# A change to a kernel

A Trainium2 kernel in raw Bass. Each change is traced through the code before it is run; then its result is given, and at the end why.

## The inputs

From the reference program:

~~~python
D_MODEL = 1024
BATCH = 1
SEQ = 256
DEPTH = 2
HEAD_DIM = 64
NA_HEADS = 8
DIFF_HEADS = 4
GQA_Q_HEADS = 8
GQA_KV_HEADS = 2
BRANCH_WIDTH = 512
N_BRANCHES = 3
D_FF = 2816
GRID_W = 64
NA_WIN_ROWS = 8
NA_WIN_COLS = 16
WINDOW = 128
BLOCK = 128
T5_BUCKETS = 32
T5_MAX_DIST = 128
T5_HEADS = DIFF_HEADS + GQA_Q_HEADS
NEG_INF = -1e30
EPS = 1e-6
PROJ_SPLITS = (
    NA_HEADS * HEAD_DIM, NA_HEADS * HEAD_DIM, NA_HEADS * HEAD_DIM,
    DIFF_HEADS * 2 * HEAD_DIM, DIFF_HEADS * 2 * HEAD_DIM, DIFF_HEADS * 2 * HEAD_DIM,
    GQA_Q_HEADS * HEAD_DIM, GQA_KV_HEADS * HEAD_DIM, GQA_KV_HEADS * HEAD_DIM,
)
W_IN_COLS = sum(PROJ_SPLITS)
PROJ_OFFSETS = tuple(sum(PROJ_SPLITS[:i + 1]) for i in range(len(PROJ_SPLITS) - 1))
DEPTH_2 = 1
CTX_LEN = 256
ATTN_HEADS = 8
ATTN_KV_HEADS = 2
GQA_GROUP = ATTN_HEADS // ATTN_KV_HEADS
RET_HEADS = 4
RET_QK_DIM = 64
RET_V_DIM = 128
ATTN_WIDTH = ATTN_HEADS * HEAD_DIM
RET_WIDTH = RET_HEADS * RET_V_DIM
PROJ_DIM = sum(PROJ_SIZES)
def setup_inputs(seed=0):
    out = dict(first_inputs(seed))
    for name, value in second_inputs(seed + 1).items():
        if name != "x":
            out[name + "_2"] = value
    return out
def setup_inputs(seed=0):
    import zlib
    import numpy as np
    out = dict(_drawn_inputs(seed))
    spreads = {}
    factors = {'b_gate': 8.0,
     'na_rpb': 3.671,
     'diff_subln_g': 3.543,
     'gqa_sink': 8.0,
     'b_ada_2': 5.007,
     'norm1_g_2': 3.627,
     'attn_q_norm_2': 8.0,
     'attn_k_norm_2': 8.0,
     'ret_gn_g_2': 5.542,
     'ret_gn_b_2': 8.0,
     'norm2_g_2': 3.077,
     'moe_b_grp_2': 8.0,
     'moe_b_exp_2': 7.673}
    for name, (base, spread) in spreads.items():
        noise = np.random.default_rng([zlib.crc32(name.encode()), seed]).standard_normal(out[name].shape)
        drawn = base * np.exp(spread * noise) if base else spread * noise
        out[name] = jnp.asarray(drawn.astype(out[name].dtype))
    for name, factor in factors.items():
        out[name] = (out[name] * factor).astype(out[name].dtype)
    return out
~~~

## The kernel

This version passes the check below. Parts that the changes do not touch are left out, as marked.

~~~python
import math
from contextlib import ExitStack
import numpy as np
import concourse.bass as bass
from concourse import mybir
ALU = mybir.AluOpType
ACT = mybir.ActivationFunctionType
F32 = mybir.dt.float32
FR = mybir.dt.float32r
U32 = mybir.dt.uint32
I32 = mybir.dt.int32
AX = mybir.AxisListType
P = 128
T = 256
TT = T // P
D = 1024
KD = D // P
# ... lines 18 to 30 left out
QUAD = 4
BLOCKS = -(-((T * TOP_K + EXPERTS * (SLOTS - 1)) // SLOTS) // QUAD) * QUAD
COMMON = EXPERTS
FIXED = QUAD
FAR, FAR_STEP = float(EXPERTS * SLOTS), float(T)
OFF = 16384.0
ZONE = 4 * (2304 + 22 * 256 + 12 * 256 + 16 * 256 + 3072 + 4608 + 2048 + 1024)
RAW = 6
# ... lines 39 to 45 stand in the diff
for _name, _n in (("ident", P), ("anti", P), ("na_mask", 64), ("rope_cos", T), ("rope_sin", T),
                  ("rope_turn", P), ("head_ones", P), ("distance", 2 * T), ("iota8", 8),
                  ("lam_init", 2), ("ada_sum", 2), ("bucket", 512), ("window", 512)):
    CONST[_name] = (_at, _n)
    _at += _n
CONST_N = _at
CONST_KEPT = CONST_N - 1024
CONST_MOE = CONST_N
# ... lines 54 to 60 left out
def constants():
# ... lines 62 to 73 left out
    row, col = (t // 64).astype(np.float32), (t % 64).astype(np.float32)
    angle = np.concatenate([freqs[:, None] * row[None], freqs[:, None] * col[None]], 0).astype(np.float32)
# ... lines 76 to 153 left out
def stream_plan():
# ... lines 155 to 180 left out
    for pair in range(BLOCKS // 2):
        for kind in ("moe_gate", "moe_up", "moe_down"):
            plan.extend((kind, 2 * pair + e, j, 0) for j in range(2) for e in range(2))
# ... lines 184 to 199 left out
def build(nc, I, out):
    ctx = ExitStack()
    with ctx:
        def sb(name, shape, dt=F32):
            return ctx.enter_context(nc.sbuf_tensor(name, shape, dt))
        def ev(name):
            return ctx.enter_context(nc.semaphore(name))
        ps = ctx.enter_context(nc.psum_tensor("ps", [P, 8, 512], F32))
        with nc.sbuf_tensor("ring_over", [P, RING_OVER, LONG], F32) as ring_over:
            pass
        W = sb("W", [P, RAW, PIECE])
        WH = sb("WH", [P, PAIRS, PIECE], FR)
# ... lines 212 to 217 stand in the diff
        C = sb("C", [P, CONST_KEPT])
        ones = sb("ones", [P, P])
        vec = sb("vec", [P, 256])
        eps = sb("eps", [P, 1])
        eps_sq = sb("eps_sq", [P, 1])
        nm = sb("nm", [P, 4, 2])
        mx = sb("mx", [P, 4, 2])
        sm = sb("sm", [P, 4, 2])
# ... lines 226 to 231 left out
        bgh = sb("bgh", [P, 48])
        table = sb("table", [32, 12])
        dec = sb("dec", [P, 8])
        dect = sb("dect", [P, 8])
        lf = sb("lf", [P, 8])
        lf256 = sb("lf256", [P, 8])
        MOD = sb("MOD", [P, 48, 2])
# ... lines 239 to 244 stand in the diff
        lrow = sb("lrow", [1, 40])
        fold = sb("fold", [P, 40])
        LGE = sb("LGE", [P, TT, 40])
        rtok = sb("rtok", [P, TT])
        shift_of = sb("shift_of", [P, KD])
        rt = sb("rt", [P, 16, 32])
        ri = sb("ri", [P, 4, 8], U32)
# ... lines 252 to 258 left out
        with nc.sbuf_tensor("hl_place", [P, LONG], F32) as hl_place:
            pass
        hl = sb("hl", [P, KD, T], FR)
        def zone(*wanted):
            with ExitStack() as place_of:
                return [place_of.enter_context(nc.sbuf_tensor(*w)) for w in wanted]
# ... lines 265 to 274 left out
        hT = zone(("gap", [P, ZONE // 4], F32), ("hT", [P, KD, T], F32))[1]
        h2h, h2l, XT, turned_place, Sel, Sel_a, SelW, SelW_a, SelT, sgE, hidE, hidT, yS, \
            place, slot, blocks, scan, first, ring_zone = zone(
            ("h2h", [P, TT, D], FR), ("h2l", [P, TT, D], FR), ("XT", [P, KD, QUAD * SLOTS], F32),
            ("turned_place", [P, LONG], F32),
            ("Sel", [P, TT, 2 * P], FR), ("Sel_a", [P, TT, 2 * P], F32), ("SelW", [P, 2, TT, P], F32),
            ("SelW_a", [P, TT, P], F32), ("SelT", [P, 2, T], F32),
            ("sgE", [P, 512], F32), ("hidE", [P, 512], F32), ("hidT", [P, HIDDEN, P], F32), ("yS", [P, D], F32),
            ("place", [P, TT, EXPERTS], F32), ("slot", [P, 3, TT, EXPERTS], F32), ("blocks", [P, EXPERTS], F32),
            ("scan", [P, 2, 2 * EXPERTS], F32), ("first", [P, EXPERTS], F32),
            ("ring_zone", [P, RING_ZONE, LONG], F32))
        flat = lambda a: a.rearrange("p a b -> p (a b)")
        sg, hid_f = S[:, 0:2, :], S[:, 2:4, :]
        xtok = flat(mT[:, :, :]).rearrange("p (a n) -> p a n", a=TT)
        ctok = flat(gT[:, 0:8, :]).rearrange("p (a n) -> p a n", a=TT)
        otok = flat(mT[:, :, :]).rearrange("p (a n) -> p a n", a=TT)
        vrow = PT[:, 0, 0:256].rearrange("p (a n) -> p a n", a=2)
        padt = PT[:, 0, 256:384]
        lamrow = flat(T5[:, :, :])[:, 512:1024]
        lamprod = flat(T5[:, :, :])[:, 1024:1280]
        t5row = flat(T5[:, :, :])[0:12, 0:512]
        bucket = flat(T5[:, :, :])[0:32, 1280:1792]
        ada_row = PT[:, 1, :].rearrange("p (a n) -> p a n", a=2)
        cT = gT[:, 8:16, :]
        nT = flat(T5[:, :, :])[:, 0:2048].rearrange("p (k t) -> p k t", k=KD)
# ... lines 300 to 302 left out
        VR = flat(T5[:, :, :])[:, 0:2048].rearrange("p (a n) -> p a n", a=4)
        VA = flat(V[:, :, :])[:, 0:512].rearrange("p (a n) -> p a n", a=4)
        raw = flat(Z[:, :, :]).rearrange("p (a n) -> p a n", a=6)
        WG = PT[:, 0, :].rearrange("p (k n) -> p k n", k=KD)
        tmpD = flat(mT[:, :, :])[:, 0:512]
# ... lines 308 to 310 left out
            return a[:, j // 2, :].rearrange("p (k m) -> p k m", k=KD)[:, :, at:at + 64]
        def const(name, rows=P):
            at, n = CONST[name]
            return C[0:rows, at:at + n]
        def col(name, k=0):
            return vec[:, VEC[name][0] + k:VEC[name][0] + k + 1]
        def cols(name):
            at, n = VEC[name]
# ... lines 319 to 325 stand in the diff
        t5_rep = nc.dram_tensor("t5_rep", (12, P, 512), F32, kind="Internal").ap()
        def load_na(queue, l):
            for half in range(2):
                first = l * NA_H * NA_SHIFTS * NA_ROW + (1 - half) * P + NA_SHIFTS - 1
                for h in range(NA_H):
                    src = bass.AP(tensor=na_rep.tensor, offset=first + h * NA_SHIFTS * NA_ROW,
                                  ap=[[NA_ROW - 1, NA_SHIFTS], [P, 6], [1, 64]])
                    queue.dma_start(Z[half * 64:half * 64 + 64, h, :].rearrange("p (a n) -> p a n", a=6), src)\
                        .then_inc(r_load, 16)
        mod_scr = nc.dram_tensor("mod_scr", (D,), F32, kind="Internal").ap()
        gate_scr = nc.dram_tensor("gate_scr", (D,), F32, kind="Internal").ap()
# ... lines 337 to 341 left out
        raw_loaded = [ev(f"raw_loaded{i}") for i in range(RAW)]
# ... lines 343 to 409 left out
        ring_loaded = [ev(f"ring_loaded{i}") for i in range(RING)]
        x2_ready = ev("mixed_x_ready")
        lg_ready = ev("logits_ready")
        x_turned = ev("scaled_x_turned")
        lc_ready = ev("logits_copied")
        rtok_ready = ev("row_factor_ready")
        wg_ready = ev("router_scaled")
        lrow_ready = ev("logit_bias_row")
        shift_scr = ev("shift_written")
        shift_load = ev("shift_load")
        gate_scr_written = ev("gate_written")
        gate_load = ev("gate_rows_load")
        x_in_rows = ev("x_in_rows")
        selw_ready = ev("weighted_selection_ready")
        route_a = ev("route_arg")
        route_e = ev("route_exp")
        route = ev("route_ready")
        last_ready = ev("last_results_ready")
        last_norm = ev("last_norm_factor_ready")
        otile = ev("out_tile_ready")
        otile_act = ev("out_tile_of_scalar_ready")
        final_load = ev("final_gain_rows_load")
        square_sums = ev("last_square_sums_ready")
# ... lines 433 to 445 left out
        moe_at = plan.index(("moe_gate", 0, 0, 0))
        rest_at = plan.index(("moe_gate", COMMON, 0, 0))
        def piece_place(i):
            if i < moe_at:
                return W[:, i % RAW, :], raw_loaded[i % RAW], 16 * (i // RAW + 1)
            n = (i - moe_at) % RING
            if n < RING_OVER:
                tile = ring_over[:, n, :]
# ... lines 454 to 460 stand in the diff
                return False
            return n < used + free or (n < used + ahead and split_at[n] - RAW < split_at[max(used - 3, 0)])
        def split_place(n):
            return WH[:, n % PAIRS, :], WL[:, n % PAIRS, :], n - PAIRS
        block = ctx.enter_context(nc.Block())
        def piece_source(kind, key, c, half):
            if kind == "ffn_down":
                w = I["ffn_w_down"][key[0], key[1]]
# ... lines 469 to 474 left out
            elif kind in ("moe_gate", "moe_up"):
                w = I["moe_w_gate_2" if kind == "moe_gate" else "moe_w_up_2"][0, bass.ds(key, 1)]
                return w.rearrange("o (p k) n -> p (o k) n", k=KD)[:, 4 * c:4 * c + 4, :]
            elif kind == "moe_down":
                w = I["moe_w_down_2"][0, bass.ds(key, 1)]
# ... lines 480 to 485 left out
        def _(sp):
# ... lines 487 to 490 left out
            def spread(dst, src, n):
                row = bass.AP(tensor=src.tensor, offset=0, ap=[[0, P], [1, n]])
                sp.dma_start(dst, row).then_inc(loads, 16)
# ... lines 494 to 517 left out
                    sp.dma_start(ada_w[ada_buffer(u)][:, half, :].rearrange("p (k n) -> p k n", k=4),
                                 w[:, 4 * half:4 * half + 4, u * 256:(u + 1) * 256])\
                        .then_inc(ada_loaded[ada_buffer(u)], 16)
            def first_experts(pieces):
                for n in pieces:
                    if n == RING_RAW:
                        sp.wait_ge(pair_used, len(split_at))
                    if n == RING_OVER:
# ... lines 526 to 537 stand in the diff
                    kind, e, c, half = plan[moe_at + n]
# ... lines 539 to 550 stand in the diff
                            load_ada(u)
                    if kind == "w_o" and half == 0 and c % 2 == 0:
                        load_ada(first_ada(key, 1) + c // 2)
                    if plan[i] == ("w_branch", 0, 8, 0):
                        sp.wait_ge(qk_free, NA_H)
                        load_na(sp, 1)
                    back = i - (RING if i >= moe_at else RAW)
                    if back >= 0:
# ... lines 559 to 567 left out
                    if plan[i] == ("w_in2", 0, CHUNK[ORDER[0]], 0):
                        sp.dma_start(moe_const[:, :], I["consts"][:, CONST_MOE:]).then_inc(moe_load, 16)
                        sp.wait_ge(m_ready, KD * DEPTH)
                        sp.dma_start(mod_scr.rearrange("(k p) -> p k", p=P), MOD[:, 24:32, 0], allow_slow_non_contiguous=True)\
# ... lines 572 to 582 left out
            def repeat_rows(scratch, rows, n):
                return bass.AP(tensor=scratch.tensor, offset=0, ap=[[n, rows.shape[0]], [0, rows.shape[1]], [1, n]])
            def load_t5():
                sp.wait_ge(repeated, 32)
                sp.wait_ge(setup, 2)
                src = bass.AP(tensor=t5_rep.tensor, offset=P - 1, ap=[[511, P], [P * 512, 12], [1, 3 * P]])
                sp.dma_start(T5[:, :, :], src).then_inc(t5_load, 16)
            stream(0, RAW)
# ... lines 591 to 594 left out
            stream(RAW, STORE_AT)
            store_bias_rows()
            stream(STORE_AT, REPEAT_AT[0])
            sp.wait_ge(scr, due(scr, 32))
            sp.dma_start(t5_rep, repeat_rows(t5_scr, t5_rep, 512)).then_inc(repeated, 16)
            stream(REPEAT_AT[0], REPEAT_AT[1])
            sp.dma_start(na_rep, repeat_rows(na_scr, na_rep, NA_ROW)).then_inc(repeated, 16)
            stream(REPEAT_AT[1], T5_AT)
            load_t5()
            stream(T5_AT, NA_AT)
            load_na(sp, 0)
# ... lines 606 to 618 stand in the diff
            for j in (0, 2, 1, 3):
                tt, q = j // 2, j % 2
                if tt == 0:
                    sp.wait_ge(otile, due(otile))
                else:
                    sp.wait_ge(otile_act, due(otile_act))
                sp.dma_start(out[0, tt * P:(tt + 1) * P, q * 512:(q + 1) * 512],
                                        otok[:, tt, q * 512:(q + 1) * 512]).then_inc(stored, 16)
            sp.wait_ge(stored, due(stored, 64))
        @block.tensor
        def _(pe):
# ... lines 630 to 704 left out
            def squares_by_strip():
                for k in range(KD):
# ... lines 707 to 709 left out
                    mm(ps[at:at + 32, 0, 0:T], ones[:, 0:32], mT[:, k, :], k < 4, k >= 4,
# ... lines 711 to 719 left out
            def turn_context():
# ... lines 721 to 731 left out
                for k in range(KD):
                    mm(bank[0:1, 0:40], MOD[:, 24 + k, 0:1], WR[:, k, :], k == 0, k == KD - 1,
# ... lines 734 to 981 left out
            def block_sums(bank):
                for k in range(KD):
# ... lines 984 to 986 left out
                    mm(bank[strip:strip + 32, 0:T], ones[:, 0:32], mT[:, k, :], k < 4, False)
# ... lines 988 to 1075 left out
            def group_sums():
                for j in range(2):
                    pe.wait_ge(gn_ready, due(gn_ready))
                    bank = begin()
                    mm(bank[:, 0:512], ones[:, :], mT[:, 2 * j:2 * j + 2, :], True, True, then=work_ready)
                    turns.step()
            def group_squares():
                bank = begin()
                for h in range(4):
                    if h % 2 == 0:
                        pe.wait_ge(sq_ready, due(sq_ready))
                    mm(bank[h * 32:h * 32 + 32, 0:T], ones[:, 0:32], mT[:, 4 + h, :], True, True,
# ... lines 1088 to 1097 left out
            def logits_and_squares(b):
# ... lines 1099 to 1102 left out
                for k in (2 * b, 2 * b + 1):
                    at = k % 2 * 64
                    mm(ps[at:at + 64, 0, 0:T], WG[:, k, :], xT[:, k, :], k < 2, k >= KD - 2,
                       then=lg_ready if k == KD - 1 else None)
                pe.wait_ge(sq_ready, due(sq_ready))
                for k in (2 * b, 2 * b + 1):
                    at = k % 4 * 32
                    mm(squares[at:at + 32, 0:T], ones[:, 0:32], mT[:, k, :], k < 4, k >= 4,
# ... lines 1111 to 1145 left out
            for j in range(4):
                bank = begin()
                for f in range(4):
                    k = (j % 2) * 4 + f
                    ins = nc.tensor.transpose(bank[:, f * P:(f + 1) * P], hT[:, k, (j // 2) * P:(j // 2 + 1) * P], ident)
                ins.then_inc(work_ready, 1)
                turns.step()
            def x_to_rows(bank, then=None):
                tt, q = bank // 2, bank % 2
                for j in range(4):
                    mm(ps[:, bank, j * P:(j + 1) * P], xT[:, 4 * q + j, tt * P:(tt + 1) * P], ident, j == 0, False,
# ... lines 1157 to 1165 left out
            mm(bank[:, 0:2 * n], earlier, flat(chosen[:, :, :]), True, False, then=x_turned)
            mm(bank[:, n:3 * n], ones[:, :], flat(chosen[:, :, :]), False, False)
            mm(bank[:, 2 * n:3 * n], ones[:, :], chosen[:, 0, :], False, True, then=work_ready)
            turns.step()
            def gather(quad):
                if quad == 0:
                    x_to_rows(1)
                    x_to_rows(2, then=x_in_rows)
# ... lines 1174 to 1186 left out
            def turn_selection(pair):
                pe.wait_ge(selw_ready, pair // 2 + 1)
                bank = begin()
                for tt in range(TT):
                    ins = nc.tensor.transpose(bank[:, tt * P:(tt + 1) * P], SelW[:, pair % 2, tt, :], ident)
                ins.then_inc(work_ready, 1)
                return turns.step()
            def scatter(pair, q):
                end = pair + 1 in (COMMON // 2, BLOCKS // 2)
                for tt in (1, 0):
                    mm(ps[:, 2 * tt + q, :], SelT[:, pair % 2, tt * P:(tt + 1) * P], yS[:, q * 512:(q + 1) * 512],
                       False, end, then=rows_ready if end else None)
            def hidden_product(kind, pair, x_idx=None):
                bank = begin()
                for j in range(2):
                    w = [take(kind) for e in range(2)]
                    for i in range(4):
                        k = 4 * j + i
                        for e in range(2):
                            if x_idx is not None and k % 2 + e == 0:
                                dve_did(x_idx - 3 + k // 2)
                            at = (pair % 2 * 2 + e) * SLOTS
# ... lines 1209 to 1219 left out
            def down_product():
# ... lines 1221 to 1224 left out
                for j in range(2):
                    w = [take("moe_down") for e in range(2)]
                    for c in (2 * j, 2 * j + 1):
                        for half in range(2):
                            at = (c % 2) * D + half * 512
# ... lines 1230 to 1235 left out
            def experts(first, last):
                x_idx = gather(first // QUAD)
                y_idx = None
                for pair in range(first // 2, last // 2):
                    more = pair + 1 < last // 2
                    hidden_product("moe_gate", pair, x_idx if pair % 2 == 0 else None)
                    if y_idx is not None and not more:
                        for q in range(2):
                            dve_did(y_idx - 1 + q)
                            scatter(pair - 1, q)
                    h_idx = hidden_product("moe_up", pair)
                    if y_idx is not None and more:
                        dve_did(y_idx - 1)
                        scatter(pair - 1, 0)
                    dve_did(h_idx)
                    t_idx = turn_hidden()
                    if pair == first // 2:
                        turn_selection(pair)
                    if y_idx is not None and more:
                        dve_did(y_idx)
                        scatter(pair - 1, 1)
                    if more and pair % 2 == 1:
                        x_idx = gather(pair // 2 + 1)
                    if more:
                        turn_selection(pair + 1)
# ... lines 1261 to 1271 left out
        def _(act):
# ... lines 1273 to 1278 left out
            def halves(free=0, ahead=PAIRS - 1):
                while may_split(st["split"], st["used"], free, ahead):
                    n = st["split"]
                    i = split_at[n]
                    act.wait_ge(raw_loaded[i % RAW], 16 * (i // RAW + 1))
# ... lines 1284 to 1286 left out
                    nc.scalar.activation(high, W[:, i % RAW, :], ACT.Copy).then_inc(high_ready, 1)
# ... lines 1288 to 1291 left out
            def round_and_square(gain, early=False, mixed=False):
                for b in range(4):
                    act.wait_ge(x_tiles, due(x_tiles))
                    for k in (2 * b, 2 * b + 1):
                        nc.scalar.activation(hh[:, k, :], xT[:, k, :], ACT.Copy, scale=gain(k)).then_inc(norm_h, 1)
# ... lines 1297 to 1304 left out
                for b in range(4):
                    nc.scalar.activation(mT[:, 2 * b:2 * b + 2, :], xT[:, 2 * b:2 * b + 2, :], ACT.Square)\
# ... lines 1307 to 1310 left out
            def root():
                act.wait_ge(sum_ready, due(sum_ready))
                nc.scalar.activation(rs[:, :], ps[:, 1, 0:T], ACT.Sqrt, bias=eps[:, :], scale=1.0 / (32 * D))\
                    .then_inc(rms, 1)
            def split_to(n):
                while st["split"] < n:
                    i = split_at[st["split"]]
                    act.wait_ge(raw_loaded[i % RAW], 16 * (i // RAW + 1))
                    high, _, before = split_place(st["split"])
                    act.wait_ge(pair_used, before + 1)
                    nc.scalar.activation(high, W[:, i % RAW, :], ACT.Copy).then_inc(high_ready, 1)
                    st["split"] += 1
            def context_root():
# ... lines 1324 to 1328 left out
                nc.scalar.activation(rc[:, 0, :], es[:, 0, :], ACT.Sqrt, bias=eps[:, :], scale=1.0 / D)\
# ... lines 1330 to 1336 left out
            def block_squares():
                nc.scalar.activation(rt[:, 2, 1:2], eps[:, :], ACT.Sqrt)
                for b in range(4):
                    act.wait_ge(x_tiles, due(x_tiles))
                    for k in (2 * b, 2 * b + 1):
                        nc.scalar.activation(nT[:, k, :], xT[:, k, :], ACT.Square, scale=col("final_g", k))
                    nc.scalar.activation(mT[:, 2 * b:2 * b + 2, :], xT[:, 2 * b:2 * b + 2, :], ACT.Square)\
                        .then_inc(sq_ready, 1)
                turns.step()
            def block_roots():
                bank = look()
                nc.scalar.activation(rstd[:, :], bank[:, T:2 * T], ACT.Sqrt, bias=eps_sq[:, :], scale=1.0 / (32 * D))\
                    .then_inc(rms, 1)
                nc.scalar.activation(rs[:, :], bank[:, 0:T], ACT.Sqrt, bias=eps[:, :], scale=1.0 / (32 * D))\
                    .then_inc(res_root, 1)
                turns.step()
            def round_modulated():
                for k in range(KD):
                    act.wait_ge(h_plain, due(h_plain))
                    nc.scalar.activation(hh[:, k, :], nT[:, k, :], ACT.Identity, bias=MOD[:, k, 0:1])\
# ... lines 1357 to 1412 left out
            for l in range(DEPTH):
# ... lines 1414 to 1424 left out
                for s in range(MIX_STEPS):
# ... lines 1426 to 1460 left out
                    if j is not None and j >= 16:
                        act.wait_ge(m_ready, due(m_ready))
                        nc.scalar.activation(mix_h[:, j - 16, :], mT[:, j - 16, :], ACT.Copy).then_inc(mix_high, 1)
# ... lines 1464 to 1525 left out
            for j in range(2):
                act.wait_ge(work_free, turns.n - 1 + j)
                nc.scalar.activation(mT[:, 4 + 2 * j:6 + 2 * j, :], mT[:, 2 * j:2 * j + 2, :], ACT.Square).then_inc(sq_ready, 1)
# ... lines 1529 to 1531 left out
            def scaled_x(k):
                nc.scalar.activation(hT[:, k, :], xT[:, k, :], ACT.Copy, scale=G1[:, 2, k:k + 1]).then_inc(h_ready, 1)
            for b in range(4):
                act.wait_ge(x2_ready, b + 1)
                nc.scalar.activation(mT[:, 2 * b:2 * b + 2, :], xT[:, 2 * b:2 * b + 2, :], ACT.Square)\
# ... lines 1537 to 1545 left out
            nc.scalar.activation(rstd_of[:, :], ps[:, 1, 0:TT], ACT.Sqrt, bias=eps[:, :],
                                 scale=1.0 / (32 * D)).then_inc(rms, 1)
# ... lines 1548 to 1556 left out
            def experts(first, last):
                turns.step(4)
                for pair in range(first // 2, last // 2):
                    more = pair + 1 < last // 2
# ... lines 1561 to 1563 left out
                    turns.step(pair == first // 2)
                    if more and pair % 2 == 1:
# ... lines 1566 to 1583 left out
            nc.scalar.activation(rstd_of[:, :], rstd_of[:, :], ACT.Sqrt, bias=eps[:, :], scale=1.0 / D)\
# ... lines 1585 to 1591 left out
        def _(dve):
# ... lines 1593 to 1599 left out
            def give(ins):
                ins.then_inc(work_free, 1)
                return turns.step()
# ... lines 1603 to 1607 left out
            def rests(free=0, ahead=PAIRS - 1):
                while may_split(st["split"], st["used"], free, ahead):
# ... lines 1610 to 1613 left out
                    v.tensor_tensor(low, W[:, i % RAW, :], high.bitcast(F32), ALU.subtract).then_inc(low_ready, 1)
# ... lines 1615 to 1618 left out
            def low(k, gain):
                dve.wait_ge(norm_h, due(norm_h))
                v.scalar_tensor_tensor(out=hl[:, k, :], in0=xT[:, k, :], scalar=gain(k), in1=hh[:, k, :].bitcast(F32),
                                       op0=ALU.mult, op1=ALU.subtract).then_inc(h_ready, 1)
            def update(b, scale):
                dve.wait_ge(acc_ready, due(acc_ready))
                x2 = flat(xT[:, 2 * b:2 * b + 2, :])
# ... lines 1626 to 1647 left out
            def mixed_low(k):
                dve.wait_ge(mix_high, due(mix_high))
                v.tensor_tensor(mix_l[:, k, :], mT[:, k, :], mix_h[:, k, :].bitcast(F32), ALU.subtract)\
# ... lines 1651 to 1659 left out
            def split_to(n):
                while st["split"] < n:
# ... lines 1662 to 1664 left out
                    v.tensor_tensor(low, W[:, i % RAW, :], high.bitcast(F32), ALU.subtract).then_inc(low_ready, 1)
                    st["split"] += 1
            def gains():
                given()
                for i, (a, which, of) in enumerate(((8, 0, "norm1"), (8, 1, "norm1"), (32, 0, "norm2"))):
                    ins = v.scalar_tensor_tensor(out=G1[:, i, :], in0=MOD[:, a:a + 8, which], scalar=1.0, in1=cols(of),
# ... lines 1671 to 1679 left out
            def modulate_context():
                gains()
                for b in range(5):
                    if b < 4:
                        bank = take()
                        for f in range(2):
                            k = 2 * b + f
                            ins = v.tensor_scalar(cT[:, k, :], bank[:, f * T:(f + 1) * T], G1[:, 1, k:k + 1],
                                                  MOD[:, k, 1:2], ALU.mult, ALU.add)
                        give(ins)
# ... lines 1690 to 1694 left out
                give(v.tensor_copy(lrow[:, :], bank[0:1, 0:40]))
                given()
                v.tensor_copy(rt[:, 1, 0:1], eps[:, :]).then_inc(lrow_ready, 1)
            def block_sums():
                bank = take()
                link(v.tensor_copy(rs[:, :], bank[:, 0:T]))
                give(v.scalar_tensor_tensor(out=rstd[:, :], in0=rs[:, :], scalar=EPS, in1=bank[:, T:2 * T],
                                            op0=ALU.mult, op1=ALU.add))
            def modulated():
                take()
                dve.wait_ge(rms, due(rms))
                give(v.reciprocal(rstd[:, :], rstd[:, :]))
                given()
                for k in range(KD + 1):
                    if k < KD:
                        v.scalar_tensor_tensor(out=nT[:, k, :], in0=xT[:, k, :], scalar=G1[:, 0, k:k + 1],
                                               in1=rstd[:, :], op0=ALU.mult, op1=ALU.mult).then_inc(h_plain, 1)
                    if k:
                        dve.wait_ge(norm_h, due(norm_h))
                        v.scalar_tensor_tensor(out=hl[:, k - 1, :], in0=nT[:, k - 1, :], scalar=MOD[:, k - 1, 0:1],
                                               in1=hh[:, k - 1, :].bitcast(F32), op0=ALU.add, op1=ALU.subtract)\
                            .then_inc(h_ready, 1)
            def normed_residual(k):
# ... lines 1718 to 1720 left out
                else:
                    link(v.scalar_tensor_tensor(out=xT[:, k, :], in0=xT[:, k, :], scalar=col("final_g", k),
                                                in1=rs[:, :], op0=ALU.mult, op1=ALU.mult))
            def residual(scale, waited=False):
                if not waited:
                    dve.wait_ge(acc_ready, due(acc_ready))
                for b in range(4):
                    x2 = flat(xT[:, 2 * b:2 * b + 2, :])
# ... lines 1729 to 1731 left out
                    else:
                        for f in range(2):
                            k = 2 * b + f
                            ins = v.scalar_tensor_tensor(out=xT[:, k, :], in0=ps[:, b, f * T:(f + 1) * T],
                                                         scalar=scale(k), in1=xT[:, k, :],
                                                         op0=ALU.mult, op1=ALU.add)
                        ins.then_inc(x_tiles, 1)
            def ada_rows(u):
                bank = take()
                give(v.tensor_copy(ada_row[:, u % 2, :], bank[:, 0:256]))
# ... lines 1742 to 1756 left out
            def ada_columns(u):
                bank = take()
                if u >= SUMMED_FROM:
                    give(v.tensor_tensor(MOD[:, 2 * u:2 * u + 2, 0], bank[:, 0:2], cols("b_ada")[:, 2 * u:2 * u + 2], ALU.add))
                    return
                bias = cols("b_ada")[:, 2 * u:2 * u + 2].rearrange("p (a n) -> p a n", n=1).to_broadcast([P, 2, 2])
                give(v.tensor_tensor(MOD[:, 2 * u:2 * u + 2, :], bank[:, 0:4].rearrange("p (a n) -> p a n", n=2),
                                     bias, ALU.add))
            def late_vectors():
                bank = take()
                v.tensor_copy(vec[:, 48:VEC_A], bank[:, 48:VEC_A])
                give(v.tensor_copy(vec[:, 128:128 + VEC_B], bank[:, 128:128 + VEC_B]))
# ... lines 1769 to 1775 left out
                give(v.tensor_tensor(t5row, bank[0:12, :], PT[0:12, 1, :], ALU.add))
# ... lines 1777 to 1804 left out
            def ffn(l, i):
                for b in range(FF_BLOCKS):
# ... lines 1807 to 1811 left out
                    give(v.tensor_tensor(by_two(sg[:, b % 2, :]), by_two(bank), factor_by_two(), ALU.mult))
# ... lines 1813 to 1817 left out
                    give(v.tensor_tensor(by_two(hid_f[:, b % 2, :]), by_two(bank), factor_by_two(), ALU.mult))
# ... lines 1819 to 1838 left out
                    if (l, i, b) == (1, 1, CONTEXT_AT + 2):
                        bank = take()
                        give(v.tensor_tensor(LB[:, :], bank[:, 0:40], rb[:, :], ALU.add))
# ... lines 1842 to 1855 left out
            give(v.tensor_copy(vec[:, 0:48], bank[:, 0:48]))
            given()
            for b in range(4):
                bank = take()
                give(v.tensor_copy(flat(xT[:, 2 * b:2 * b + 2, :]), bank))
# ... lines 1861 to 1866 left out
            for l in range(DEPTH):
# ... lines 1868 to 1871 left out
                for c in range(15):
# ... lines 1873 to 1883 left out
                    if c in (4, 5, 10, 11):
# ... lines 1885 to 1888 left out
                        give(ins)
                    elif c == 14:
# ... lines 1891 to 1896 left out
                        give(ins)
                    else:
                        tile = {0: 0, 1: 2, 2: 4, 3: 6, 6: 8, 7: 10, 8: 12, 9: 14, 12: 16, 13: 18}[c]
                        scale = HD ** -0.5 if c in (0, 1, 6, 7, 12, 13) else 1.0
                        give(v.scalar_tensor_tensor(out=QK[:, tile:tile + 2, :], in0=by_two(bank), scalar=scale,
                                                    in1=factor_by_two(), op0=ALU.mult, op1=ALU.mult))
                for s in range(MIX_STEPS):
# ... lines 1904 to 1920 left out
                    if j is not None:
# ... lines 1922 to 1925 left out
                        if branch == 0:
                            v.tensor_tensor(mT[:, i, :], bank[:, 0:T], g, ALU.mult).then_inc(merge_free, 1)
                            dve.wait_ge(merge_free, due(merge_free))
                        else:
                            v.tensor_tensor(rs[:, :], bank[:, 0:T], g, ALU.mult).then_inc(merge_free, 1)
                            dve.wait_ge(merge_free, due(merge_free))
                            ins = v.tensor_tensor(mT[:, i, :], mT[:, i, :], rs[:, :], ALU.add)
# ... lines 1933 to 1952 left out
                    if s < 24:
# ... lines 1954 to 1976 left out
                        if s % 2 == 1:
                            dve.wait_ge(gate_ready, due(gate_ready))
                            g = flat(gT[:, (branch % 2) * 8 + i - 1:(branch % 2) * 8 + i + 1, :])
# ... lines 1980 to 1996 left out
            def side(kind, piece):
                n = 512 if piece in (0, 1, 4, 5) else 256
                r = raw[:, piece, 0:n]
                if kind == "ss":
# ... lines 2001 to 2003 left out
                    give(v.reciprocal(rr, rr))
# ... lines 2005 to 2020 left out
                give(v.tensor_tensor(wide(S[:, 2, 0:n]), wide(bank[:, 0:n]), sin, ALU.mult))
                given()
                tile = {0: 0, 1: 2, 2: 5, 4: 8, 5: 12}[piece]
                ins = v.tensor_tensor(flat(QK[:, tile:tile + a, :]), r, S[:, 2, 0:n], ALU.add)
# ... lines 2025 to 2036 left out
            for p, g in enumerate(ORDER):
                bank = take()
                if g in (0, 1, 4):
                    give(v.tensor_copy(raw[:, g, :], bank))
                elif g == 5:
                    give(v.tensor_scalar(raw[:, g, :], bank, HD ** -0.5, None, ALU.mult))
                elif g in (2, 3):
                    v.tensor_copy(raw[:, g, 0:T], bank[:, 0:T])
                    a = 2 if g == 2 else 0
                    give(v.tensor_copy(VA[:, a:a + 2, :], bank[:, T:2 * T].rearrange("p (a n) -> p a n", a=2)))
                elif g == 6:
                    give(v.tensor_scalar(flat(QK[:, 10:12, :]), bank, HD ** -0.5, None, ALU.mult))
                elif g <= 10:
                    a = 2 if g in (7, 9) else 0
                    at = 0 if g in (7, 8) else 256
                    give(v.tensor_copy(VR[:, a:a + 2, at:at + 256], bank.rearrange("p (a n) -> p a n", a=2)))
                else:
# ... lines 2054 to 2057 left out
                    give(v.tensor_tensor(flat(QK[:, tile:tile + 2, :]), th, bank, ALU.mult))
# ... lines 2059 to 2068 left out
            for s in range(19):
                if s < 16:
# ... lines 2071 to 2076 left out
                    give(v.tensor_tensor(yT[:, 8 + s % 4, :], bank[:, 0:T], Dm[:, r, kt, :], ALU.mult))
# ... lines 2078 to 2086 left out
                if 0 <= u < 16:
                    bank = take()
                    give(v.tensor_copy(PT[:, u % 2, :], bank))
                u = s - 3
                if 0 <= u < 16:
# ... lines 2092 to 2094 left out
                    give(v.tensor_copy(yT[ob:ob + 64, h // 2, q * P:(q + 1) * P], bank[ob:ob + 64, 0:P]))
            dve.wait_ge(acc_ready, due(acc_ready, 4))
            for j in range(2):
                v.tensor_copy(flat(mT[:, 2 * j:2 * j + 2, :]), ps[:, j, :]).then_inc(gn_ready, 1)
            for j in range(2):
                dve.wait_ge(gn_ready, due(gn_ready))
                bank = take()
                o2 = flat(mT[:, 2 * j:2 * j + 2, :])
                give(v.scalar_tensor_tensor(out=o2, in0=bank, scalar=-1.0 / P, in1=o2, op0=ALU.mult, op1=ALU.add))
            take()
            dve.wait_ge(rms, due(rms))
            give(v.reciprocal(S[:, 0, 0:T], S[:, 0, 0:T]))
            for h in range(4):
                bank = take()
                give(v.scalar_tensor_tensor(out=mT[:, h, :], in0=mT[:, h, :], scalar=col("gn_g", h), in1=bank[:, 0:T],
                                            op0=ALU.mult, op1=ALU.mult))
            given()
            for h in range(4):
                v.scalar_tensor_tensor(out=yT[:, 4 + h, :], in0=mT[:, h, :], scalar=col("gn_b", h),
# ... lines 2114 to 2118 left out
            for b in range(4):
                dve.wait_ge(acc_ready, due(acc_ready))
                for f in range(2):
                    k = 2 * b + f
                    ins = v.scalar_tensor_tensor(out=xT[:, k, :], in0=ps[:, b, f * T:(f + 1) * T],
                                                 scalar=MOD[:, 16 + k, 0:1], in1=xT[:, k, :],
# ... lines 2125 to 2182 left out
            for j in range(4):
                bank = take()
                dve.wait_ge(norm_h, due(norm_h))
                give(v.scalar_tensor_tensor(out=by_part(h2l, j), in0=bank.rearrange("p (m k) -> p k m", k=KD),
# ... lines 2187 to 2194 left out
            give(v.tensor_copy(flat(place[:, :, :]), bank[:, 0:2 * n]))
# ... lines 2196 to 2213 left out
            def block_table():
# ... lines 2215 to 2235 left out
                row, far_row = rows[:, 0:BLOCKS], rows[:, BLOCKS:2 * BLOCKS]
                table_e = yS[0:1, 0:BLOCKS // 2 * n].rearrange("p (b e) -> p b e", e=n)
                for at in (0, BLOCKS // 2):
# ... lines 2239 to 2242 left out
                    link(v.tensor_reduce(row[:, part], table_e, AX.X, ALU.add))
# ... lines 2244 to 2247 left out
                link(v.scalar_tensor_tensor(out=far_row, in0=row, scalar=float(EXPERTS), in1=far_row,
                                            op0=ALU.is_ge, op1=ALU.mult))
                link(v.scalar_tensor_tensor(out=row, in0=row, scalar=float(EXPERTS), in1=row,
                                            op0=ALU.is_lt, op1=ALU.mult))
                v.tensor_copy(expert_of[:, 63:64], extra_upto[0:1, FIXED - 1:FIXED])
                link(v.tensor_tensor(expert_of[:, 0:BLOCKS], row, far_row, ALU.add))
# ... lines 2254 to 2320 left out
            def gathered(quad):
                for g in range(4):
# ... lines 2323 to 2326 left out
                    give(ins)
            def selection_turned(pair):
                bank = take()
                give(v.tensor_copy(SelT[:, pair % 2, :], bank[:, 0:T]))
            def experts(first, last):
# ... lines 2332 to 2338 left out
                for pair in range(first // 2, last // 2):
                    more = pair + 1 < last // 2
                    if more and pair % 2 == 1:
                        select(pair // 2 + 1)
                        select_weighted(pair // 2 + 1)
# ... lines 2344 to 2351 left out
                    give(v.tensor_copy(flat(hidT[:, :, :]), bank))
                    if pair == first // 2:
                        selection_turned(pair)
                    if pair == 0:
                        move_tokens()
                    if more and pair % 2 == 1:
                        gathered(pair // 2 + 1)
                    if more:
# ... lines 2360 to 2369 stand in the diff
                experts(COMMON, BLOCKS)
            dve.wait_ge(final_load, 16)
            for q in range(2):
                dve.wait_ge(row_squares, 2 * q + 1)
                v.tensor_tensor(otok[:, 1, q * 512:(q + 1) * 512], ps[:, 2 + q, :],
                                final_rows[:, q * 512:(q + 1) * 512], ALU.mult).then_inc(gained, 1)
            dve.wait_ge(row_squares, 4)
            v.tensor_tensor(rstd_of[:, :], sm[:, 0:2, 0], sm[:, 2:4, 0], ALU.add).then_inc(square_sums, 1)
# ... lines 2378 to 2385 left out
        def _(pool):
            pass
# ... lines 2388 to 2393 left out
def kernel(**inputs):
# ... lines 2395 to 2403 left out
    out = nc.dram_tensor("out_0_dram", (1, T, D), F32, kind="ExternalOutput").ap()
# ... lines 2405 to 2407 left out
~~~

## The check

Each version is built for the chip and then run in the instruction-level simulator with its race detector on. The run must end, and the outputs must be finite and agree with the reference within bounds. A version can fail by a data race, a semaphore race, a deadlock, NaN or inf, wrong values, a read of memory that it has not written, or a refusal by the build. The simulator fills memory that was never written with NaN and refuses most reads of bytes that still belong to an earlier tile.

## Change 1, to the kernel above

~~~diff
--- before.py
+++ after.py
@@ -39,7 +39,7 @@
 PAIRS = 4
 PIECE = 1024
 LONG = 2 * PIECE
-RING, RING_OVER, RING_ZONE, RING_RAW = 17, 7, 6, RAW // 2
+RING, RING_OVER, RING_ZONE, RING_RAW = 18, 7, 6, RAW // 2
 WORK = 4
 CONST = {}
 _at = 0
@@ -212,6 +212,8 @@
         WL = sb("WL", [P, PAIRS, PIECE], FR)
         xT = sb("xT", [P, KD, T])
         mT = sb("mT", [P, KD, T])
+        with nc.sbuf_tensor("gates_a", [P, 512], F32) as gates_a:
+            pass
         rs = sb("rs", [P, T])
         rstd = sb("rstd", [P, T])
         rstd_of = sb("rstd_of", [P, TT])
@@ -239,6 +241,9 @@
         sc_ = sb("sc_", [P, 8, 32])
         G1 = sb("G1", [P, 3, 8])
         qg = sb("qg", [P, 1])
+        with nc.sbuf_tensor("gates_b", [P, 512], F32) as gates_b:
+            pass
+        gates_of = (gates_a, gates_b)
         WR = sb("WR", [P, KD, 40])
         rb = sb("rb", [P, 40])
         LB = sb("LB", [P, 40])
@@ -319,7 +324,6 @@
             return vec[:, at:at + n]
         ident, anti = const("ident"), const("anti")
         final_rows = C[:, P:P + D]
-        gate_rows = flat(xT[:, 0:4, :])
         na_scr = nc.dram_tensor("na_scr", (DEPTH * NA_H * NA_ROWS, P), F32, kind="Internal").ap()
         t5_scr = nc.dram_tensor("t5_scr", (12, 512), F32, kind="Internal").ap()
         na_rep = nc.dram_tensor("na_rep", (DEPTH * NA_H, NA_SHIFTS, NA_ROW), F32, kind="Internal").ap()
@@ -454,7 +458,8 @@
             elif n < RING_OVER + RING_ZONE:
                 tile = ring_zone[:, n - RING_OVER, :]
             else:
-                tile = (hl_place[:, :], flat(mT[:, :, :]), flat(hT[:, :, :]), turned_place[:, :])[n - RING_OVER - RING_ZONE]
+                tile = (hl_place[:, :], flat(mT[:, :, :]), flat(hT[:, :, :]), turned_place[:, :],
+                        flat(xT[:, :, :]))[n - RING_OVER - RING_ZONE]
             return tile, ring_loaded[n], 16 * ((i - moe_at) // RING + 1)
         def may_split(n, used, free=0, ahead=PAIRS - 1):
             if n >= len(split_at):
@@ -526,12 +531,12 @@
                         sp.wait_ge(m_ready, 2 * KD + 4)
                         row = bass.AP(tensor=I["final_norm_g_2"].tensor, offset=0, ap=[[0, P], [1, D]])
                         sp.dma_start(final_rows, row).then_inc(final_load, 16)
-                        sp.dma_start(gate_scr.rearrange("(k p) -> p k", p=P), MOD[:, 40:48, 0], allow_slow_non_contiguous=True)\
-                            .then_inc(gate_scr_written, 16)
                     if n == RING_OVER + RING_ZONE - 1:
                         sp.wait_ge(lg_ready, 2)
-                    if n == RING - 2:
+                    if n == RING - 3:
                         sp.wait_ge(x_turned, 1)
+                    if n == RING - 1:
+                        sp.wait_ge(x_in_rows, 1)
                     if n < RING_RAW:
                         last = max(moe_at - RAW + (slot - moe_at) % RAW for slot in (2 * n, 2 * n + 1))
                         sp.wait_ge(plain_used, plain_no[last] + 1)
@@ -539,12 +544,17 @@
                     src = piece_source(kind, e, c, half)
                     tile, loaded, _ = piece_place(moe_at + n)
                     sp.dma_start(tile.rearrange("p (k n) -> p k n", k=src.shape[1]), src).then_inc(loaded, 16)
+            def load_gates(half):
+                row = bass.AP(tensor=gate_scr.tensor, offset=half * 512, ap=[[0, P], [1, 512]])
+                sp.dma_start(gates_of[half][:, :], row).then_inc(gate_load, 16)
             def stream(first, last):
                 expert = {}
                 for i in range(first, last):
                     kind, key, c, half = plan[i]
                     if plan[i] == ("w_out2", 0, OUT_ORDER[1][2], 1):
                         first_experts((*range(RING_RAW, RING_OVER), RING_OVER + RING_ZONE))
+                        sp.dma_start(gate_scr.rearrange("(k p) -> p k", p=P), MOD[:, 40:48, 0], allow_slow_non_contiguous=True)\
+                            .then_inc(gate_scr_written, 16)
                     if kind == "ffn_gate" and half == 0 and ada_unit(*key, c) is not None:
                         u = ada_unit(*key, c)
                         if key[1] == 0 or u > first_ada(*key) + 1:
@@ -606,13 +616,13 @@
             stream(NA_AT, moe_at)
             first_experts(range(RING_OVER, RING_OVER + RING_ZONE - 1))
             first_experts(range(RING_RAW))
-            first_experts((RING - 1, RING_OVER + RING_ZONE - 1, RING - 3, RING - 2))
+            first_experts((RING - 2, RING_OVER + RING_ZONE - 1, RING - 4, RING - 3, RING - 1))
             sp.wait_ge(gate_scr_written, 16)
-            sp.wait_ge(x_in_rows, 1)
-            sp.dma_start(gate_rows, bass.AP(tensor=gate_scr.tensor, offset=0, ap=[[0, P], [1, D]])).then_inc(gate_load, 16)
+            load_gates(0)
             fixed_end = plan.index(("moe_gate", FIXED, 0, 0))
             stream(moe_at + RING, fixed_end)
             sp.wait_ge(table_ready, 1)
+            load_gates(1)
             stream(fixed_end, rest_at)
             with sp.If(sp.value_load(expert_of[0:1, 63:64], min_val=0, max_val=BLOCKS) > COMMON):
                 stream(rest_at, len(plan))
@@ -2360,10 +2370,9 @@
                         selection_turned(pair + 1)
                     for half in range(2):
                         bank = take()
-                        if pair == 0 and half == 0:
-                            dve.wait_ge(gate_load, 16)
-                        give(v.tensor_tensor(yS[:, half * 512:(half + 1) * 512], bank,
-                                             gate_rows[:, half * 512:(half + 1) * 512], ALU.mult))
+                        if pair == 0:
+                            dve.wait_ge(gate_load, 16 * (half + 1))
+                        give(v.tensor_tensor(yS[:, half * 512:(half + 1) * 512], bank, gates_of[half][:, :], ALU.mult))
             dve.wait_ge(shift_load, 16)
             experts(0, COMMON)
             with dve.If(dve.value_load(expert_of[0:1, 63:64], min_val=0, max_val=BLOCKS) > COMMON):
~~~

### Trace

1. Hunks in order.
   - `RING` goes from 17 to 18.
   - `gates_a`, 512 floats, is opened and closed ahead of `rs`.
   - `gates_b`, 512 floats, is opened and closed ahead of `WR`; `gates_of` names both.
   - `gate_rows`, a view of `xT[:, 0:4, :]`, is removed.
   - `piece_place` gains a last tile, `flat(xT)`.
   - `first_experts`: the `gate_scr` store leaves one branch, the `x_turned` wait is keyed `RING - 3`, and a wait on `x_in_rows` is added for `RING - 1`.
   - `load_gates(half)` is new: one DMA of 512 columns, adding 16 to `gate_load`.
   - The `gate_scr` store moves to the `w_out2` branch.
   - The tail order is renumbered; `load_gates(0)` precedes the stream to `fixed_end`, and `load_gates(1)` follows `table_ready`.
   - DVE waits for `gate_load` at 16 and then 32 in pair 0, and multiplies by `gates_of[half]`.

2. Ring numbering. `RING_OVER + RING_ZONE` is 13, so slots 13 to 17 are `hl_place`, `mT`, `hT`, `turned_place`, `xT`. The old tail was (16, 12, 14, 15); the new one is (16, 12, 14, 15, 17). `RING - 3` is 15, the same `hT` slot that waited on `x_turned`. `xT` holds 8*256 = 2048 floats, equal to `LONG`. The new slot is filled once in the prologue, and `stream(moe_at + RING, ...)` begins at piece 18. The numbering is consistent.

3. Can slot 17 overwrite `xT` while it is read? SP waits `x_in_rows` at 1, set by `x_to_rows(2, then=x_in_rows)` in `gather(0)`. TensorE matmuls complete in program order, so banks turned before that call are covered. Bank 2 reads `xT[:, 0:4]`; banks 1 and 3 read the upper half, which the old gate rows did not touch. Bank 1 is turned just before. The calls for banks 0 and 3 are not printed, so a late bank 3 cannot be ruled out, nor is one shown.

4. Overlay sizes. `rs` and `rstd` are 256 floats each, so `gates_a` covers exactly those two. `gates_b` covers `WR` (320), `rb` (40), `LB` (40), `lrow` (40), `fold` (40) and the first 32 floats of `LGE`. These bytes are later backed by the named tensors, so space hardly grows. Each multiply takes a PSUM bank and one SBUF tensor and writes SBUF, which is legal.

5. Are the overlaid bytes dead? `load_gates(0)` follows the `x_in_rows` wait. The printed uses of `rs` and `rstd` belong to earlier norms and the branch merge, whose results feed `xT` and the products before that point. `load_gates(1)` follows `table_ready`, which comes after the routing that consumes the logits. The printed lines show no later reader. Later uses, if any, lie in omitted lines.

6. Is `MOD[:, 40:48, 0]` written before the moved store? The `m_ready` wait at `2 * KD + 4` stays under `n == RING_OVER` and is not met by `first_experts((3, 4, 5, 6, 13))`. That call does meet `n == RING_RAW`, with `sp.wait_ge(pair_used, len(split_at))`, and SP has streamed through the second block's weights, whose consumption depends on earlier DVE work. The adaptive units are loaded with the first block's `ffn_gate` and `w_o` pieces. The exact DVE slot of units 20 to 23 is omitted, but the chain points to them being finished. SP later waits `gate_scr_written` at 16, from its only increment, before either row load.

7. Can SP and DVE block each other? Each expert pair has 12 pieces, so `fixed_end` is `moe_at + 24`. Pieces 18 to 23 reuse slots 0 to 5, which hold pair 0's gate pieces 0 to 3 and up pieces 4 and 5. PE consumes these before the down product, so SP can reach `table_ready` without DVE's gate multiplication. DVE's wait for 32 then needs `table_ready` to precede it.

8. Where is `table_ready` raised? The increment is not printed. `block_table` uses `yS[0:1, ...]` as scratch, the same tile that pair 0's gate multiply writes and `scatter` reads. That places it naturally before pair 0's `yS` write, and it is also the placement that avoids the block in step 7. Raising it after the half-1 wait would be a cycle.

9. What does `gate_load` at 16 prove under that placement? Increments: `load_gates(0)` adds 16 and `load_gates(1)` adds 16, on the same semaphore. DVE's order is then: raise `table_ready`, later `wait_ge(gate_load, 16)`. SP's order is: issue load 0, stream six pieces on ring semaphores, wait `table_ready`, issue load 1. No SP line between the two loads waits for `gate_load`.

10. Does anything else order load 0's completion before load 1's issue? Waits for slots 0 to 5 concern PE's use of weights, and PE does not read the gate rows. `table_ready` precedes the only gate wait. No printed wait closes the gap. So both DMAs can be in flight while DVE waits for 16.

11. Does the shared SP queue help? The Trainium skill, on DMA, states that completion is not FIFO per issuing engine, and that two in-flight DMAs sharing a semaphore can let an early threshold pass with the later one's increments. Load 1's sixteen increments, or a mix such as eight from each, can meet the wait for 16. With such a mix, half 0 would read `gates_a` while load 0 still writes it. The wait for 32 is sound, since it is the sum of both.

12. Among the other multi-DMA uses printed, `repeated` is waited on at 32 for two DMAs and `stored` at 64 for four, which are full counts; ring slots have a semaphore each. The new half-0 wait is a partial count over unordered increments. In time load 0 will usually land first, so values would normally be right.

13. Weighing. The leading fault is the half-0 wait on `gate_load`, which increments from either load can satisfy; it is a structural semaphore fault, independent of timing. Behind it stand the unprinted bank-3 read of `xT` and the unprinted place of `table_ready`. The forecast is a semaphore race reported on `gate_load`, with some chance of a pass if an omitted line, or a per-queue order in the detector, orders the two loads.

Verdict before the run: it fails with a semaphore race (chance of passing: 36 in 100).

### Result

The version failed with a semaphore race.

~~~text
SemaphoreRace: DVE (I-22442) waits for semaphore $205 gate_rows_load >= 16, which can be met by SP (I-1091) (incremented it to 16) and also by SP (I-1105) (incremented it to 32): on hardware the wait may pass after either.
~~~

## Trying a fix

Steps 9 to 11 found this: DVE's `gate_rows_load >= 16` can be met by SP I-1091, `load_gates(0)`, or SP I-1105, `load_gates(1)`, which reaches 32. An SP wait makes load 1 follow load 0's increments without another semaphore.

~~~diff
--- before.py
+++ after.py
@@ -623,4 +623,5 @@
             stream(moe_at + RING, fixed_end)
             sp.wait_ge(table_ready, 1)
+            sp.wait_ge(gate_load, 16)
             load_gates(1)
             stream(fixed_end, rest_at)
~~~

Only load 0 can meet SP's new wait, and load 1 is issued after it, so load 1's increment is ordered after all that DVE counts at 16. Load 0 needs nothing from DVE's gate multiplication, so the wait adds no cycle. DVE's 32 still counts both loads. What remains is a fault hidden behind the first: late readers of `xT`, `rs` or the tiles under `gates_b` in left-out lines. A pass is likelier. Chance of passing: 83 in 100.

The patched version passed the check.

The pass confirms that the half-0 wait on `gate_load` no longer counts load 1, and the check reports no second fault behind it; the patched version was not run on a chip. The patch cures the fault. It gives up the overlap of the two loads, and it holds SP before the pieces from `fixed_end` until load 0 has landed. Another place to mend is `load_gates`, with one semaphore per half.

## Why change 1 failed

The rule comes from the Trainium skill's DMA page: each participating engine adds its own +1, completion is not FIFO per issuing engine, and with two DMAs in flight on one semaphore a lower threshold can pass on the later one's increments. By that page a chip could multiply by stale `gates_a` bytes. Before the change a single DMA incremented `gate_load`, so 16 was its full count.

The trace in hindsight. The trace's forecast was right. Steps 9 to 11 decided it, and they hold. The arithmetic holds on recount: slot 17 for `xT`, 512 floats under `gates_a`, 480 plus 32 under `gates_b`, `fixed_end` at `moe_at + 24`.

Steps 3, 5, 6 and 8 lean on left-out lines: the bank-3 turn, later readers, the writes of `MOD[:, 40:48, 0]`, and the place of `table_ready`. Step 12's "will usually land first" is a guess. The patched version keeps those placements and passed, so the check finds no fault in them; that settles nothing about a chip.

To carry over. When several DMAs share a semaphore, check at every wait below the full total that each increment it does not count is ordered after that wait, or after the increments it counts. Waiting for the earlier DMA's completion before the later one is issued gives that order; a semaphore for each DMA is another way.
